# A change to a kernel

A Trainium2 kernel in raw Bass for eight cores. Each change is traced through the code before it is run; then its result is given, and at the end why.

## The inputs

From the reference program:

~~~python
D_MODEL = 1024
BATCH = 8
SEQ = 2048
DEPTH = 1
DEC_BATCH = 16
DEC_SEQ = 32
CHUNK = 64
D_MIX = D_MODEL
D_CONV = D_MIX // 2
CONV_WIDTH = 31
CONV_BUF = CONV_WIDTH - 1
D_HGRN = D_MIX - D_CONV
HGRN_HEADS = 4
HGRN_DK = D_HGRN // HGRN_HEADS
HGRN_DV = D_HGRN // HGRN_HEADS
D_IN = 2 * D_CONV + 4 * D_HGRN
SPLITS = (D_CONV, 2 * D_CONV, 2 * D_CONV + D_HGRN, 2 * D_CONV + 2 * D_HGRN, 2 * D_CONV + 3 * D_HGRN)
N_MEM = 256
MEM_HEADS = 4
MEM_HEAD_DIM = D_MODEL // MEM_HEADS
D_FF = 2816
EPS = 1e-6
def setup_inputs(seed: int = 0) -> dict:
    key = jax.random.key(seed)
    ks = iter(jax.random.split(key, 40))
    def nrm(shape, scale):
        return jax.random.normal(next(ks), shape, jnp.float32) * scale
    def gain(shape):
        return 1.0 + nrm(shape, 0.02)
    return {
        'x_prompt': nrm((BATCH, SEQ, D_MODEL), 1.0),
        'x_sample': nrm((DEC_BATCH, DEC_SEQ, D_MODEL), 1.0),
        'mem_prompt': nrm((BATCH, N_MEM, D_MODEL), 1.0),
        'state_conv': nrm((DEPTH, DEC_BATCH, CONV_BUF, D_CONV), 0.5),
        'state_hgrn': nrm((DEPTH, DEC_BATCH, HGRN_HEADS, HGRN_DK, HGRN_DV), 0.5),
        'cache_mem_k': nrm((DEPTH, DEC_BATCH, N_MEM, MEM_HEADS, MEM_HEAD_DIM), 1.0),
        'cache_mem_v': nrm((DEPTH, DEC_BATCH, N_MEM, MEM_HEADS, MEM_HEAD_DIM), 1.0),
        'ffn1_norm': gain((DEPTH, D_MODEL)),
        'ffn1_w_gate': nrm((DEPTH, D_MODEL, D_FF), D_MODEL ** -0.5),
        'ffn1_w_up': nrm((DEPTH, D_MODEL, D_FF), D_MODEL ** -0.5),
        'ffn1_w_down': nrm((DEPTH, D_FF, D_MODEL), D_FF ** -0.5),
        'mix_norm': gain((DEPTH, D_MODEL)),
        'w_in': nrm((DEPTH, D_MODEL, D_IN), D_MODEL ** -0.5),
        'conv_dw': nrm((DEPTH, CONV_WIDTH, D_CONV), CONV_WIDTH ** -0.5),
        'conv_dw_b': nrm((DEPTH, D_CONV), 0.02),
        'conv_ln_g': gain((DEPTH, D_CONV)),
        'conv_ln_b': nrm((DEPTH, D_CONV), 0.02),
        'hgrn_lb': nrm((DEPTH + 1, D_HGRN), 0.1),
        'hgrn_norm': gain((DEPTH, HGRN_HEADS, HGRN_DV)),
        'w_out': nrm((DEPTH, D_MIX, D_MODEL), D_MIX ** -0.5),
        'mem_norm': gain((DEPTH, D_MODEL)),
        'mem_wk': nrm((DEPTH, D_MODEL, D_MODEL), D_MODEL ** -0.5),
        'mem_wv': nrm((DEPTH, D_MODEL, D_MODEL), D_MODEL ** -0.5),
        'xattn_norm': gain((DEPTH, D_MODEL)),
        'xattn_wq': nrm((DEPTH, D_MODEL, D_MODEL), D_MODEL ** -0.5),
        'xattn_wo': nrm((DEPTH, D_MODEL, D_MODEL), D_MODEL ** -0.5),
        'ffn2_norm': gain((DEPTH, D_MODEL)),
        'ffn2_w_gate': nrm((DEPTH, D_MODEL, D_FF), D_MODEL ** -0.5),
        'ffn2_w_up': nrm((DEPTH, D_MODEL, D_FF), D_MODEL ** -0.5),
        'ffn2_w_down': nrm((DEPTH, D_FF, D_MODEL), D_FF ** -0.5),
        'final_norm': gain((D_MODEL,)),
    }
~~~

## The kernel

This version passes the check below. Parts that the changes do not touch are left out, as marked.

~~~python
import numpy as np
from contextlib import ExitStack
import concourse.bass as bass
import concourse.mybir as mybir
from concourse.bass_utils import run_bass_kernel_spmd
F32 = mybir.dt.float32
BF16 = mybir.dt.bfloat16
AF = mybir.ActivationFunctionType
ALU = mybir.AluOpType
AX = mybir.AxisListType
D = 1024
KC = 8
# ... lines 13 to 27 left out
class Waits:
# ... lines 29 to 31 left out
    def wait_ge(self, sem, v):
        if v > self.had.get(sem.name, 0):
            self.had[sem.name] = v
            self.e.wait_ge(sem, v)
def rows_of(t):
    return 128 if t < 16 else 64
def build_nc():
# ... lines 39 to 75 left out
    with ExitStack() as st:
        def sb(name, shape, dt):
            return st.enter_context(nc.sbuf_tensor("sb_" + name, list(shape), dt))
        def sem(name):
            return st.enter_context(nc.semaphore(name))
# ... lines 81 to 89 left out
        xnb = [sb(f"xnb{i}", [128, D], BF16) for i in range(2)]
# ... lines 91 to 137 left out
        xgC = [at(8192 * i, f"xgC{i}", [128, KC, 512], BF16) for i in range(2)]
# ... lines 139 to 157 left out
        qk0 = xres[:, 12:14, :].rearrange("p a b -> p (a b)").bitcast(BF16)
        qd = [qk0[:, 0:2048].rearrange("p (h n) -> p h n", h=4), at(50176, "qd1", [128, 4, 512], BF16)]
        kd = [qk0[:, 2048:4096].rearrange("p (h n) -> p h n", h=4), at(54272, "kd1", [128, 4, 512], BF16)]
        xr = [xres[:, 14 + i, :] for i in range(3)]
        xgH = [at(8192 * i, f"xgH{i}", [128, KC, 512], BF16) for i in range(2)]
        fgt = [at(33792 + 2048 * i, f"fgt{i}", [128, 512], F32) for i in range(2)]
        gc = [at(37888 + 2048 * i, f"gc{i}", [128, 512], F32) for i in range(2)]
        eg = at(41984, "eg", [128, 512], F32)
        qs = [at(44032 + 2048 * i, f"qs{i}", [128, 512], F32) for i in range(2)]
        rstP = at(48128, "rstP", [128, 512], F32)
        vtm = [at(58368 + 1024 * i, f"vtm{i}", [128, 512], BF16) for i in range(4)]
        sgh = [at(62464 + 2048 * i, f"sgh{i}", [128, 512], F32) for i in range(4)]
        kdT = [at(70656 + 1024 * i, f"kdT{i}", [128, 512], BF16) for i in range(2)]
        ATm = [at(72704 + 1024 * i, f"ATm{i}", [128, 4, 128], BF16) for i in range(2)]
        Sst = at(74752, "Sst", [128, 4, 128], F32)
        Ut = at(76800, "Ut", [128, 4, 128], F32)
        Sb = [at(78848 + 1024 * i, f"Sb{i}", [128, 4, 128], BF16) for i in range(3)]
        osum = [at(81920 + 32 * i, f"osum{i}", [128, 4], F32) for i in range(2)]
        rso = [at(81984 + 32 * i, f"rso{i}", [128, 4], F32) for i in range(2)]
        ojk = at(82048, "ojk", [128, 512], BF16)
        ymh = [at(83968 + 1024 * i, f"ymh{i}", [128, 512], BF16) for i in range(2)]
        ymhT = [at(86016 + 1024 * i, f"ymhT{i}", [128, 4, 128], BF16) for i in range(2)]
        SS = [at(88064 + 2048 * i, f"SS{i}", [128, 4, 128], F32) for i in range(2)]
        SbS = [at(92160 + 1024 * i, f"SbS{i}", [128, 4, 128], BF16) for i in range(2)]
        wq = at(TO, "wq", [128, KC, D], BF16)
        wo = at(TO + 16384, "wo", [128, KC, D], BF16)
        tri64 = at(TL, "tri64", [128, 128], F32)
        tri32 = at(TL + 512, "tri32", [64, 64], F32)
        rstS = at(TO + 32768, "rstS", [128, 256], F32)
        KT = [at(0, "KT0", [128, KC, NMEM], BF16), at(50176, "KT1", [128, KC, NMEM], BF16), at(54272, "KT2", [128, KC, NMEM], BF16)]
        Vt = [at(4096, "Vt0", [128, 2, D], BF16), at(58368, "Vt1", [128, 2, D], BF16), at(62464, "Vt2", [128, 2, D], BF16)]
        xgA = [at(33792 + 8192 * i, f"xgA{i}", [128, KC, 512], BF16) for i in range(2)]
        xgAS = at(24576, "xgAS", [128, KC, 64], BF16)
        qT = [at(8192 + 8192 * i, f"qT{i}", [128, KC, 512], BF16) for i in range(2)]
        qTS = at(25600, "qTS", [128, KC, 64], BF16)
        PnT = [at(26624 + 2048 * i, f"PnT{i}", [128, 8, 128], BF16) for i in range(2)]
        Pf = [at(66560 + 4096 * i, f"Pf{i}", [128, 4, NMEM], F32) for i in range(2)]
        Pn = [at(74752 + 2048 * i, f"Pn{i}", [128, 4, NMEM], BF16) for i in range(2)]
        oT = [at(78848 + 2048 * i, f"oT{i}", [128, KC, 128], BF16) for i in range(2)]
        mx = at(TL + 1024, "mx", [128, 8], F32)
        nmx = at(TL + 1056, "nmx", [128, 8], F32)
        rsum = at(TL + 1088, "rsum", [128, 8], F32)
        rrec = at(TL + 1120, "rrec", [128, 8], F32)
        BF, B1, B2, B3, B4, B5, B6, B7 = banks("t", [("T", BF16), ("a", F32), ("b", F32), ("c", F32), ("d", F32),
                                                   ("e", F32), ("f", F32), ("g", F32)])
        B0 = BF[:, :].bitcast(F32)
        B4b = B4[:, :].bitcast(BF16)
        GBANK = [B1, B2, B3]
        pg, pu, pd = [B1, B2], [B3, B4], [B5, B6, B7]
        l_idf = sem("l_idf"); l_xt = [sem(f"l_xt{i}") for i in range(4)]; l_x = [sem(f"l_x{i}") for i in range(5)]; l_gb = sem("l_gb")
        l_wga = sem("l_wga"); l_wua = sem("l_wua")
        l_wg = [sem(f"l_wg{i}") for i in range(2)]
        l_wu = [sem(f"l_wu{i}") for i in range(2)]
        l_wd = [sem(f"l_wd{i}") for i in range(2)]
        l_mem = sem("l_mem"); l_wkv = sem("l_wkv"); l_ck = sem("l_ck")
        l_wl = sem("l_wl"); l_sm = sem("l_sm"); l_ch = sem("l_ch")
        l_winc = sem("l_winc"); l_ub = [sem("l_ub0"), sem("l_ub1")]; l_ubS = sem("l_ubS")
        l_win = [sem(f"l_win{i}") for i in range(4)]; l_wout = sem("l_wout"); l_wog = [sem(f"l_wog{i}") for i in range(3)]
        l_xg = [sem("l_xg0"), sem("l_xg1")]; l_xr = [sem(f"l_xr{i}") for i in range(3)]
        l_rst = sem("l_rst"); l_tri = sem("l_tri"); l_S = sem("l_S")
        l_wq = sem("l_wq"); l_wo = sem("l_wo"); l_kv0 = sem("l_kv0"); l_kvs = sem("l_kvs"); l_cvs = sem("l_cvs")
        l_x2 = [sem(f"l_x2{i}") for i in range(4)]
        t_kvo = [sem("t_kvo0"), sem("t_kvo1")]; t_kv = sem("t_kv")
        t_x1 = [sem(f"t_x1{i}") for i in range(5)]; t_xg = [sem("t_xg0"), sem("t_xg1")]
        t_cvo = sem("t_cvo"); t_x2 = sem("t_x2"); t_S = sem("t_S"); t_y = [sem(f"t_y{i}") for i in range(4)]
        s_sq = sem("s_sq"); s_mh = sem("s_mh"); s_ms = sem("s_ms"); s_rs = sem("s_rs")
        s_xn = sem("s_xn"); s_xT = sem("s_xT"); s_xTc = sem("s_xTc"); s_idb = sem("s_idb")
        s_pg = sem("s_pg"); s_pu = sem("s_pu"); s_pd = sem("s_pd"); s_sg = sem("s_sg"); s_h = sem("s_h"); s_xa = sem("s_xa")
        s_kvd = sem("s_kvd"); s_kve = sem("s_kve"); s_toep = sem("s_toep")
        s_cv = sem("s_cv"); s_cg = sem("s_cg"); s_tn = sem("s_tn"); s_cu = sem("s_cu"); s_cue = sem("s_cue")
        s_hz = sem("s_hz"); s_hp = sem("s_hp"); s_hc = sem("s_hc"); s_halo = sem("s_halo")
        s_cvu = sem("s_cvu"); s_acc = sem("s_acc"); s_bs = sem("s_bs"); s_bg = sem("s_bg"); s_lr = sem("s_lr")
        s_yh = sem("s_yh"); s_yT = sem("s_yT"); s_ymc = sem("s_ymc"); s_cop = sem("s_cop"); s_cvo = sem("s_cvo")
        s_lb = sem("s_lb"); s_fc = sem("s_fc"); s_wog = sem("s_wog"); s_SbS = sem("s_SbS")
        s_grp = sem("s_grp"); s_vc = sem("s_vc"); s_gt = sem("s_gt"); s_qs = sem("s_qs")
        s_tf = sem("s_tf"); s_f = sem("s_f"); s_lf = sem("s_lf"); s_gc = sem("s_gc")
        s_eg = sem("s_eg"); s_egn = sem("s_egn"); s_egl = sem("s_egl"); s_qd = sem("s_qd"); s_kd = sem("s_kd")
        s_kT = sem("s_kT"); s_kTc = sem("s_kTc"); s_AT = sem("s_AT"); s_ATm = sem("s_ATm"); s_P = sem("s_P")
        s_U = sem("s_U"); s_S = sem("s_S"); s_Sb = sem("s_Sb"); s_o = sem("s_o"); s_osq = sem("s_osq"); s_rso = sem("s_rso")
        s_yy = sem("s_yy"); s_hT = sem("s_hT"); s_hTc = sem("s_hTc"); s_res = sem("s_res")
        s_qc = sem("s_qc"); s_sc = sem("s_sc"); s_mx = sem("s_mx"); s_nmx = sem("s_nmx")
        s_ex = sem("s_ex"); s_rr = sem("s_rr"); s_Pn = sem("s_Pn"); s_pt = sem("s_pt"); s_PTc = sem("s_PTc")
        s_pv = sem("s_pv"); s_oT = sem("s_oT"); s_ares = sem("s_ares")
        s_y = sem("s_y")
        ITEMS = [(gi, b) for gi in range(len(FG)) for b in range(5)]
        NI = len(ITEMS)
        U = [0]
        DN = [0]
        for gi_, b_ in ITEMS:
            U.append(U[-1] + FG[gi_][1])
            DN.append(DN[-1] + 2 * len(FT[b_]))
        XA = DN[-1]
        UA = U[-1]
        WARM = (120, 40)
        KVS = {7: 0, 8: 1, 9: 2, 10: 3, 12: 4, 13: 5, 14: 6, 15: 7, 16: 8, 17: 9, 19: 10, 20: 11, 22: 12, 23: 13}
        TOEP = {17: [6], 18: [7], 19: [8], 20: [9], 21: [10], 22: [11], 23: [12],
                24: [0, 1], 25: [2, 3], 26: [4, 5], 27: [13, 14], 28: [15]}
        AQS = {14: (0, 1, 2), 15: (3, 4, 5), 16: (6, 7)}
        GSEQ = []
        for u_ in range(-7, 17):
            if 0 <= u_ + 3 <= 16:
                GSEQ += [("v", u_ + 3), ("g", u_ + 3)]
            if 0 <= u_ + 7 <= 16:
                GSEQ += [("q", u_ + 7), ("f", u_ + 7)]
            GSEQ += [("aq", c_) for c_ in AQS.get(u_, ())]
            if 0 <= u_ <= 16:
                GSEQ += [("out", 2 * u_), ("out", 2 * u_ + 1)]
        QPLAN = {0: [(1, 0), (1, 1), (1, 2)], 1: [(1, 3), (1, 4), (1, 5)], 2: [(1, 6), (1, 7)]}
        for a_ in range(3, 15):
            b_ = 2 + (a_ - 3) // 4
            QPLAN[a_] = [(b_, 2 * ((a_ - 3) % 4)), (b_, 2 * ((a_ - 3) % 4) + 1)]
        for a_ in range(-1, 18):
            GSEQ += [("aq", 8 * b_ + c_) for b_, c_ in QPLAN.get(a_, [])]
            if 1 <= a_:
                GSEQ += [("wo", 2 * (a_ - 1)), ("wo", 2 * (a_ - 1) + 1)]
        GPOS = {kg: i for i, kg in enumerate(GSEQ)}
        def made(kind, m):
            return GPOS[(kind, m)] + 1
        ANORM = {-1: [6, 7], 1: [8, 9], 2: [10, 11], 3: [12], 4: [13], 5: [14], 6: [15], 7: [16]}
        def heads_done(b):
            return 4 * b + 4 if b < 4 else 17
        def head_cols(i):
            return 512 if i < 16 else 256
        def sp(e):
            w = Waits(e)
            def gain(n, src):
                w.wait_ge(s_xn, n)
                e.dma_start(out=gb[:], in_=src.partition_broadcast(128)).then_inc(l_gb, 16)
            e.dma_start(out=idf[:], in_=ident_d).then_inc(l_idf, 16)
            for t in range(4):
                e.dma_start(out=xres[:, t, :], in_=x_in[t * 128:(t + 1) * 128, :]).then_inc(l_xt[t], 16)
                if t == 0:
                    gain(0, n_ffn1)
            for g in range(1, 4):
                if g == 1:
                    w.wait_ge(l_wg[0], 16)
                    for t in range(4):
                        w.wait_ge(s_xn, t + 1)
                        e.dma_start(out=xres[:, 4 + t, :], in_=x_in[512 + t * 128:640 + t * 128, :]).then_inc(l_xt[t], 16)
                    continue
                w.wait_ge(l_xt[3], 32)
                if g == 3:
                    w.wait_ge(l_x[2], 16)
                e.dma_start(out=xres[:, 4 * g:4 * g + 4, :],
                            in_=x_in[g * 512:(g + 1) * 512, :].rearrange("(t p) d -> p t d", p=128)).then_inc(l_x[g], 16)
            e.dma_start(out=xres[0:64, 16, :], in_=x_in[2048:2112, :]).then_inc(l_x[4], 16)
            w.wait_ge(l_wd[1], 16)
            e.dma_start(out=memt[:], in_=mem_in.rearrange("(t p) d -> p t d", p=128)).then_inc(l_mem, 16)
            for tt, dd in ((lb2, lb2_d), (gn, gn_d)):
                e.dma_start(out=tt[:], in_=dd).then_inc(l_sm, 16)
            for tt, dd in ((clg, clg_d), (clb, clb_d)):
                e.dma_start(out=tt[:], in_=dd).then_inc(l_sm, 16)
            gain(NBMEM, n_mem)
            gain(NBMIX, n_mix)
            for s in range(4):
                mt, dh = s // 2, s % 2
                w.wait_ge(s_kve, s + 1)
                e.dma_start(out=mv_out[mt * 128:(mt + 1) * 128, dh * 512:(dh + 1) * 512], in_=kvo[s % 2][:]).then_inc(t_kvo[s % 2], 16)
            e.dma_start(out=v0d, in_=kb[:]).then_inc(t_kv, 16)
            for s in range(4, 8):
                mt, dh = (s - 4) // 2, s % 2
                w.wait_ge(s_kve, s + 1)
                e.dma_start(out=mk_out[mt * 128:(mt + 1) * 128, dh * 512:(dh + 1) * 512], in_=kvo[s % 2][:]).then_inc(t_kvo[s % 2], 16)
            for i in range(3):
                w.wait_ge(s_kve, 10 + 2 * i)
                e.dma_start(out=ktd[i], in_=ktst[:]).then_inc(t_kv, 16)
            for b in range(4):
# ... lines 325 to 336 left out
            def xg_store(b):
                w.wait_ge(s_xTc, NBMIX + 4 * b + 4)
                e.dma_start(out=xnd[b], in_=xgC[b % 2][:]).then_inc(t_xg[b % 2], 16)
# ... lines 340 to 433 left out
            for t in range(NT):
                w.wait_ge(s_y, t + 1)
# ... lines 436 to 619 left out
        def pe(e):
            w = Waits(e)
            def norm_T(n, rows=128):
# ... lines 623 to 625 left out
                for k in range(KC):
                    mm = e.transpose(out=BF[:, k * 128:k * 128 + rows], in_=xnb[n % 2][0:rows, k * 128:(k + 1) * 128],
# ... lines 628 to 776 left out
            def pairs(b, ccs):
                n = MN[b]
                xg = xgC[b % 2] if b < 4 else xgS
# ... lines 780 to 863 left out
                    if had == "v":
                        w.wait_ge(s_vc, hm + 1)
                    if had == "g":
                        w.wait_ge(s_gt, hm + 1)
                    if had == "q":
                        w.wait_ge(s_qs, hm + 1)
                    if had == "f":
                        w.wait_ge(s_tf, hm + 1)
                    if had == "out":
                        w.wait_ge(s_res, hm + 1)
                    if had == "aq":
                        w.wait_ge(s_qc, hm + 1)
                    if had == "wo":
                        w.wait_ge(s_ares, hm + 1)
                return GBANK[k % 3]
            def h_tokens(kind, part, t):
                b = t // 4
                rows = rows_of(t)
                bank = group_bank(kind, t)
                w.wait_ge(l_win[part], 16)
                if b < 4:
                    w.wait_ge(l_xg[b % 2], 16 * (b // 2 + 1))
                for k in range(KC):
                    lhs = xgH[b % 2][:, k, (t % 4) * 128:(t % 4) * 128 + 128] if b < 4 else xgS[:, k, :]
                    mm = e.matmul(bank[0:rows, :], lhsT=lhs, rhs=win[part][:, k, :], start=(k == 0), stop=(k == KC - 1))
                mm.then_inc(s_grp, 1)
            def h_head(kind, part, i):
                b, h = i // 4, i % 4
                bank = group_bank(kind, i)
                w.wait_ge(l_win[part], 16)
                if b < 4:
                    w.wait_ge(l_xg[b % 2], 16 * (b // 2 + 1))
                    for k in range(KC):
                        mm = e.matmul(bank[:, :], lhsT=win[part][:, k, h * 128:(h + 1) * 128], rhs=xgH[b % 2][:, k, :],
                                      start=(k == 0), stop=(k == KC - 1))
                else:
                    w.wait_ge(s_xTc, NBMIX + NT)
                    for hh in range(4):
                        for k in range(KC):
                            mm = e.matmul(bank[:, hh * 64:(hh + 1) * 64], lhsT=win[part][:, k, hh * 128:(hh + 1) * 128],
                                          rhs=xgS[:, k, :], start=(k == 0), stop=(k == KC - 1))
                mm.then_inc(s_grp, 1)
            def k_T(t):
                b, lo, rows = t // 4, (t % 4) * 128, rows_of(t)
                w.wait_ge(s_kd, heads_done(b))
                w.wait_ge(s_kTc, t)
                w.wait_ge(s_cvo, 3)
                for h in range(4):
                    mm = e.transpose(out=B4b[0:rows, h * 128:(h + 1) * 128], in_=kd[b % 2][:, h, lo:lo + rows], identity=idb[:])
                mm.then_inc(s_kT, 1)
            def h_scores(t):
                b, lo, rows = t // 4, (t % 4) * 128, rows_of(t)
                w.wait_ge(s_qd, heads_done(b))
                w.wait_ge(s_acc, 20)
                w.wait_ge(s_ATm, t)
                for h in range(4):
                    mm = e.matmul(B5[0:rows, h * 128:h * 128 + rows], lhsT=kd[b % 2][:, h, lo:lo + rows],
                                  rhs=qd[b % 2][:, h, lo:lo + rows], start=True, stop=True)
                mm.then_inc(s_AT, 1)
            def h_state(t, c):
                cl = 64 if t < 16 else 32
                w.wait_ge(s_kTc, t + 1)
                w.wait_ge(s_vc, t + 1)
                w.wait_ge(s_U, 2 * t + c)
                for h in range(4):
                    mm = e.matmul(B6[:, h * 128:(h + 1) * 128], lhsT=kdT[t % 2][c * cl:(c + 1) * cl, h * 128:(h + 1) * 128],
                                  rhs=vtm[t % 4][c * cl:(c + 1) * cl, h * 128:(h + 1) * 128], start=True, stop=True)
                mm.then_inc(s_P, 1)
            def h_o(t):
                b, lo, rows = t // 4, (t % 4) * 128, rows_of(t)
                cl = rows // 2
                w.wait_ge(s_ATm, t + 1)
                w.wait_ge(s_yy, t)
                w.wait_ge(s_ymc, 20)
                if t < 16:
                    w.wait_ge(s_hz, 4)
                    w.wait_ge(s_Sb, 2 * t + 1)
                    Sc = (Sb[(2 * t) % 3], Sb[(2 * t + 1) % 3])
                else:
                    w.wait_ge(s_SbS, 2)
                    Sc = SbS
                for h in range(4):
                    e.matmul(B7[0:rows, h * 128:(h + 1) * 128], lhsT=ATm[t % 2][0:rows, h, 0:rows],
                             rhs=vtm[t % 4][0:rows, h * 128:(h + 1) * 128], start=True, stop=False)
                    for c in range(2):
                        mm = e.matmul(B7[c * cl:(c + 1) * cl, h * 128:(h + 1) * 128],
                                      lhsT=qd[b % 2][:, h, lo + c * cl:lo + (c + 1) * cl], rhs=Sc[c][:, h, :],
                                      start=False, stop=True)
                mm.then_inc(s_o, 1)
            def h_yT(u, norms):
                rows = rows_of(u)
                w.wait_ge(s_yy, u + 1)
                w.wait_ge(s_hTc, u)
                w.wait_ge(s_xTc, norms)
                for h in range(4):
                    mm = e.transpose(out=BF[:, h * 128:h * 128 + rows], in_=ymh[u % 2][0:rows, h * 128:(h + 1) * 128],
                                     identity=idb[0:rows, 0:rows])
                mm.then_inc(s_hT, 1)
            def h_out(u, dh):
                rows = rows_of(u)
                bank = group_bank("out", 2 * u + dh)
                w.wait_ge(l_wout, 16)
                w.wait_ge(s_wog, 4)
                w.wait_ge(s_ymc, 16 if u < 16 else 20)
                for c in range(4):
                    e.matmul(bank[0:rows, :], lhsT=ymc[:, c, u * 128:u * 128 + rows], rhs=wout[:, c, dh * 512:(dh + 1) * 512],
                             start=(c == 0), stop=False)
                w.wait_ge(s_hTc, u + 1)
                for c in range(4):
                    mm = e.matmul(bank[0:rows, :], lhsT=ymhT[u % 2][:, c, 0:rows], rhs=wout[:, 4 + c, dh * 512:(dh + 1) * 512],
                                  start=False, stop=(c == 3))
                mm.then_inc(s_grp, 1)
            def attn_q(b, c):
                n = MN[b]
                xg = xgA[b % 2] if b < 4 else xgAS
                bank = group_bank("aq", 8 * b + c)
                w.wait_ge(l_wq, 16)
                w.wait_ge(s_xTc, NBATT + min(NT, 4 * b + 4))
                for k in range(KC):
                    mm = e.matmul(bank[:, 0:n], lhsT=wq[:, k, c * 128:(c + 1) * 128], rhs=xg[:, k, 0:n],
                                  start=(k == 0), stop=(k == KC - 1))
                mm.then_inc(s_grp, 1)
            def h_slot(u):
                t = u + 1
                i = u + 7
                tile = 0 <= t <= 16
                aq = list(AQS.get(u, ()))
                if tile:
                    k_T(t)
                    h_scores(t)
                if 0 <= u + 3 <= 16:
                    h_tokens("v", 2, u + 3)
                if tile and aq:
                    attn_q(0, aq.pop(0))
                if tile:
                    h_state(t, 0)
                if 0 <= u + 3 <= 16:
                    h_tokens("g", 3, u + 3)
                if tile and aq:
                    attn_q(0, aq.pop(0))
                if tile:
                    h_state(t, 1)
                if u >= 0:
                    h_yT(u, 36 if u <= 12 else 38 if u == 13 else 40)
                if i <= 16:
                    h_head("q", 0, i)
                    h_head("f", 1, i)
                for c in aq:
                    attn_q(0, c)
                if tile:
                    h_o(t)
                if u == 16:
                    w.wait_ge(s_hTc, 17)
                    norm_T(NBATT + 4)
                if u >= 0:
                    h_out(u, 0)
                    if u in (12, 13):
                        norm_T(NBATT + 2 * (u - 12))
                    if u == 16:
                        norm_T(NBATT + 5)
                    h_out(u, 1)
                    if u in (12, 13):
                        norm_T(NBATT + 2 * (u - 12) + 1)
            def scores(a):
                lc, rows, b = (a % 4) * 128, rows_of(a), a // 4
                w.wait_ge(s_qc, 8 * b + 8)
                w.wait_ge(l_kv0, 32)
                w.wait_ge(s_kTc, 17)
                w.wait_ge(s_ATm, 17)
                w.wait_ge(s_ex, 4 * a)
                if a == 16:
# ... lines 1035 to 1174 left out
        def act(e):
# ... lines 1176 to 1201 left out
            def ffn(p):
# ... lines 1203 to 1219 left out
                for i, (gi, b) in enumerate(ITEMS):
                    n = FB[b][1]
                    nxt = FT[b + 1] if gi == 0 and b < 4 else []
                    for fi in range(FG[gi][1]):
                        u = p * UA + U[i] + fi
                        w.wait_ge(s_pg, u + 1)
                        w.wait_ge(s_h, u - 1)
                        e.activation(out=sg[u % 2][:, 0:n], in_=pg[u % 2][:, 0:n], func=AF.Silu).then_inc(s_sg, 1)
                        for j in ((0, 1), (2, 3), (), ())[fi] if p == 1 or i > 0 else ((), (0, 1), (2,), ())[fi]:
                            if j < len(nxt):
                                sq(nxt[j])
                        if p == 0 and i == 0 and fi == 3:
                            cp(4)
                            cp(5)
                            sq(7)
                            cp(6)
                            cp(7)
                        for j in ((), (0,), (1,), (2, 3))[fi] if p == 1 or i > 1 else () if i == 0 else ((), (), (0, 1), (2, 3))[fi]:
                            if j < len(nxt):
                                cp(nxt[j])
                        if p == 0 and i == 27:
                            w.wait_ge(s_xa, DN[25] + 2 * fi + 2)
                            square(NBMIX + fi, fi)
                        if p == 0 and i == 28 and fi >= 1:
                            norm_copy(NBMIX + fi - 1, xgC[0][:, :, (fi - 1) * 128:fi * 128])
                        if p == 0 and i == 29 and fi == 0:
                            norm_copy(NBMIX + 3, xgC[0][:, :, 384:512])
                    if p == 0 and i == 4:
                        w.wait_ge(l_mem, 16)
                        for mt in range(2):
                            w.wait_ge(s_sq, NBMEM + mt)
                            e.activation(out=sqj[:], in_=memt[:, mt, :], func=AF.Square, scale=1.0 / 32.0,
                                         accum_out=mss[:, mt:mt + 1]).then_inc(s_sq, 1)
                    if p == 0 and i - 1 in (5, 6):
                        norm_copy(NBMEM + i - 6, mnT[:, :, (i - 6) * 128:(i - 5) * 128])
                    if p == 0 and i - 1 in KVS:
                        kv_evict(KVS[i - 1])
                    if p == 0 and i == 29:
                        w.wait_ge(s_xa, DN[27])
                        for t in range(4, 8):
                            square(NBMIX + t, t)
                    if p == 1 and i > 25:
                        final_squares(i - 1)
                if p == 1:
                    final_squares(NI - 1)
            def final_squares(i):
                for k, t in enumerate(FT[ITEMS[i][1]]):
                    w.wait_ge(s_xa, XA + DN[i] + 2 * k + 2)
                    square(NBFIN + t, t)
            def tanh_gate(b, cc):
                i, n = 4 * b + cc, MN[b]
                w.wait_ge(s_cg, i + 1)
                if i >= 2:
                    w.wait_ge(s_cu, i - 1)
                if i >= 14:
                    w.wait_ge(s_cue, i - 13)
                e.activation(out=tnc[i % 2][:, 0:n], in_=(B3, B4)[i % 2][:, 0:n], func=AF.Tanh, scale=0.5).then_inc(s_tn, 1)
            def mix_copy(t):
                b, lo = t // 4, (t % 4) * 128
                if b < 4:
                    if b >= 2:
                        w.wait_ge(t_xg[b % 2], 16)
                    norm_copy(NBMIX + t, xgC[b % 2][:, :, lo:lo + 128])
                else:
                    norm_copy(NBMIX + t, xgS[:], 64)
            def ymc_out(b, cc):
                w.wait_ge(s_yT, 4 * b + cc + 1)
                w.wait_ge(l_sm, 64)
                e.activation(out=ymc[:, cc, 512 * b:512 * b + 512], in_=B7[:, :], func=AF.Silu,
                             bias=clb[:, cc:cc + 1], scale=clg[:, cc:cc + 1]).then_inc(s_ymc, 1)
            def ymc_sample():
                w.wait_ge(s_yT, 17)
                for cc in range(4):
                    e.activation(out=ymc[:, cc, 2048:2112], in_=B7[:, cc * 64:(cc + 1) * 64], func=AF.Silu,
                                 bias=clb[:, cc:cc + 1], scale=clg[:, cc:cc + 1]).then_inc(s_ymc, 1)
            def conv_slot(b):
                def sq(cc):
                    t = 4 * b + 8 + cc
                    if t < NT:
                        w.wait_ge(s_xa, XA)
                        square(NBMIX + t, t)
                def cp(cc):
                    t = 4 * b + 4 + cc
                    if t < NT:
                        mix_copy(t)
                for cc in range(4):
                    tanh_gate(b, cc)
                    cp(cc)
                    sq(cc)
                if b == 2:
                    for cc in range(4):
                        ymc_out(0, cc)
            def cvo_copy(k):
                w.wait_ge(s_cop, k + 1)
                w.wait_ge(t_cvo, 16 * k)
                w.wait_ge(s_hp, 1)
                e.activation(out=cvo[:], in_=B4[0:30, :], func=AF.Copy, scale=0.5).then_inc(s_cvo, 1)
            def state_copy(t, c):
                w.wait_ge(s_hz, 4)
                w.wait_ge(s_S, 2 * t + 1 + c)
                if c == 0 and t >= 1:
                    w.wait_ge(s_o, t)
                e.copy(out=Sb[(2 * t + 1 + c) % 3][:], in_=Sst[:]).then_inc(s_Sb, 1)
            def h_slot(u):
                t = u + 1
                i7, i6, i5 = u + 7, u + 6, u + 5
                aq = list(AQS.get(u, ()))
                if 0 <= t <= 16:
                    rows = rows_of(t)
                    w.wait_ge(s_kT, t + 1)
                    if t >= 2:
                        w.wait_ge(s_P, 2 * t - 2)
                    e.copy(out=kdT[t % 2][0:rows, :], in_=B4b[0:rows, 0:512]).then_inc(s_kTc, 1)
                if 0 <= i6 <= 16:
                    n = head_cols(i6)
                    w.wait_ge(s_f, i6 + 1)
                    w.wait_ge(s_kd, i6 - 1)
                    e.activation(out=gc[i6 % 2][:, 0:n], in_=fgt[i6 % 2][:, 0:n], func=AF.Ln).then_inc(s_lf, 1)
                if 0 <= i5 <= 16:
                    n = head_cols(i5)
                    w.wait_ge(s_gc, i5 + 1)
                    w.wait_ge(s_egl, i5)
                    w.wait_ge(s_qd, i5)
                    e.activation(out=eg[:, 0:n], in_=gc[i5 % 2][:, 0:n], func=AF.Exp).then_inc(s_eg, 1)
                    w.wait_ge(s_eg, i5 + 1)
                    e.activation(out=gc[i5 % 2][:, 0:n], in_=gc[i5 % 2][:, 0:n], func=AF.Exp, scale=-1.0).then_inc(s_egn, 1)
                if aq and t <= 16:
                    q_copy(0, aq.pop(0))
                if 0 <= u + 3 <= 16:
                    v, rows = u + 3, rows_of(u + 3)
                    vb = GBANK[GPOS[("v", v)] % 3]
                    w.wait_ge(s_grp, made("v", v))
                    if v >= 4:
                        w.wait_ge(s_o, v - 3)
                        w.wait_ge(s_P, 2 * (v - 3))
                    e.copy(out=vtm[v % 4][0:rows, :], in_=vb[0:rows, :]).then_inc(s_vc, 1)
                if 9 <= u and t <= 15:
                    state_copy(t, 0)
                if 0 <= u + 3 <= 16:
                    gbk = GBANK[GPOS[("g", v)] % 3]
                    w.wait_ge(s_grp, made("g", v))
                    if v >= 4:
                        w.wait_ge(s_yy, v - 3)
                    e.activation(out=sgh[v % 4][0:rows, :], in_=gbk[0:rows, :], func=AF.Silu).then_inc(s_gt, 1)
                if u == -3:
                    ymc_out(2, 3)
                if u == -2:
                    ymc_out(3, 3)
                    cvo_copy(1)
                if aq and t <= 16:
                    q_copy(0, aq.pop(0))
                if 0 <= t <= 15 and u < 9:
                    state_copy(t, 0)
                if 0 <= i7 <= 16:
                    n = head_cols(i7)
                    qb = GBANK[GPOS[("q", i7)] % 3]
                    w.wait_ge(s_grp, made("q", i7))
                    w.wait_ge(s_qd, i7 - 1)
                    e.activation(out=qs[i7 % 2][:, 0:n], in_=qb[:, 0:n], func=AF.Silu).then_inc(s_qs, 1)
                if 0 <= t <= 15:
                    state_copy(t, 1)
                if 0 <= i7 <= 16:
                    fb = GBANK[GPOS[("f", i7)] % 3]
                    w.wait_ge(s_grp, made("f", i7))
                    w.wait_ge(s_kd, i7 - 1)
                    e.activation(out=fgt[i7 % 2][:, 0:n], in_=fb[:, 0:n], func=AF.Tanh, scale=0.5).then_inc(s_tf, 1)
                for c in aq:
                    q_copy(0, c)
# ... lines 1388 to 1508 left out
        def dve(e):
            w = Waits(e)
            def norm_scale(n, t, gains):
# ... lines 1512 to 1515 left out
                e.scalar_tensor_tensor(out=xnb[n % 2][0:rows, :], in0=xres[0:rows, t, :], scalar=rstd[0:rows, t:t + 1], in1=gb[0:rows, :],
# ... lines 1517 to 1527 left out
            def ffn(p):
# ... lines 1529 to 1538 left out
                def hidden(i):
# ... lines 1540 to 1558 left out
                    if p == 0 and i in (5, 6):
# ... lines 1560 to 1564 left out
                        e.scalar_tensor_tensor(out=xnb[n % 2][:], in0=memt[:, mt, :], scalar=mrs[:, mt:mt + 1], in1=gb[:],
                                               op0=ALU.mult, op1=ALU.mult).then_inc(s_xn, 1)
                def final_scale(i, k):
                    tl = FT[ITEMS[i][1]]
                    if k < len(tl):
# ... lines 1570 to 1575 left out
                        e.scalar_tensor_tensor(out=yb[t % 4][0:rows, :], in0=xres[0:rows, t, :], scalar=rstd[0:rows, t:t + 1], in1=gb[0:rows, :],
                                               op0=ALU.mult, op1=ALU.mult).then_inc(s_y, 1)
# ... lines 1578 to 2003 left out
~~~

## The check

Each version is built for the chip and then run in the instruction-level simulator with its race detector on. The run must end, and the outputs must be finite and agree with the reference within bounds. A version can fail by a data race, a semaphore race, a deadlock, NaN or inf, wrong values, a read of memory that it has not written, or a refusal by the build. The simulator fills memory that was never written with NaN and refuses most reads of bytes that still belong to an earlier tile.

## Change 1, to the kernel above

~~~diff
--- before.py
+++ after.py
@@ -238,7 +238,7 @@
         s_qc = sem("s_qc"); s_sc = sem("s_sc"); s_mx = sem("s_mx"); s_nmx = sem("s_nmx")
         s_ex = sem("s_ex"); s_rr = sem("s_rr"); s_Pn = sem("s_Pn"); s_pt = sem("s_pt"); s_PTc = sem("s_PTc")
         s_pv = sem("s_pv"); s_oT = sem("s_oT"); s_ares = sem("s_ares")
-        s_y = sem("s_y")
+        s_y = sem("s_y"); l_tt = sem("l_tt")
         ITEMS = [(gi, b) for gi in range(len(FG)) for b in range(5)]
         NI = len(ITEMS)
         U = [0]
@@ -1302,6 +1302,8 @@
                     t = 4 * b + 4 + cc
                     if t < NT:
                         mix_copy(t)
+                    if t == 8:
+                        e.dma_start_transpose(out=xgC[0][:, :, 0:128], in_=xnb[0][:, :]).then_inc(l_tt, 16)
                 for cc in range(4):
                     tanh_gate(b, cc)
                     cp(cc)
~~~

### Trace

1. Hunks in order.
 - Semaphore line: adds `l_tt = sem("l_tt")`.
 - `cp(cc)` in ACT's `conv_slot(b)`: when `t == 8`, ACT issues `e.dma_start_transpose(out=xgC[0][:, :, 0:128], in_=xnb[0][:, :]).then_inc(l_tt, 16)`. It reads SBUF `xnb[0]` and writes the first 128 columns of all 8 chunks of `xgC[0]`. No PSUM bank is touched.

2. Is there room for `l_tt`? The printed declarations total 152 names, counting lists by length, and the new one makes 153. The core has 256 semaphores, of which some are reserved. The omitted lines may declare others, but nothing printed points to exhaustion. Nothing printed waits on `l_tt`: its only printed uses are its declaration and this increment. So no wait can be met by wrong increments, and none can block on it.

3. When does the branch fire? `t = 4 * b + 4 + cc`. For b=0 the values are 4..7. For b=1, cc=0 the value is 8. For b=2 they are 12..15, and b=3 starts at 16. It fires once, just after `mix_copy(8)` and before ACT's `sq(0)` in the same trip.

4. Is the operand legal? `xnb[0]` is `[128, D]` BF16, so elements are two bytes and 128 partitions is a multiple of 16. The issuer is ACT, an HWDGE engine, and the destination is SBUF. The output is 128 × 8 × 128 and the input 128 × 1024, so the counts agree, with output `[p, k, n]` as the natural image of input `[n, k*128+p]`. The chunk step of 512 BF16 is 1024 bytes; `xgC[0]` sits at offset 0 of its region, whose base is not printed. The constraints on the Trainium skill's DMA page (two-byte dtype, partition multiple of 16, SBUF target, HWDGE) are met. How the builder treats a three-dimensional output is not printed, so a small chance of refusal stays open.

5. Which norm does `xnb[0]` hold? `h_yT` waits `s_xTc` for 36 before the attention norms, and `h_head` uses `NBMIX + NT` for all mix norms. With 17 tiles this gives `NBMIX` = 19. Tile 8 is norm 27, and `norm_scale` writes `xnb[n % 2]`, which is `xnb[1]`. The buffer named in the DMA holds norm 26 (tile 7) or, once DVE moves on, norm 28 (tile 9). So even a perfectly timed transfer puts the wrong tile into the columns of tile 8.

6. Is the DMA's read of `xnb[0]` ordered with its writers? Norm 28 is written by DVE: `e.scalar_tensor_tensor(out=xnb[n % 2][0:rows, :], ...)`. Its waits are in omitted lines. No printed wait names the new `l_tt`, and the passing code had no DMA reader of `xnb`, so any existing wait covers PE's `norm_T` reading. After `mix_copy(8)` the PE transposes of norm 26 are long done, since `norm_T(27)` follows it on PE. DVE can therefore write norm 28 while the DMA is still reading. Nothing closes this suspicion: it is a race between a DMA read and a DVE write.

7. Is the DMA's write of `xgC[0]` ordered? `mix_copy(8)` waits `t_xg[0]` for 16, so the earlier store of block 0 is finished. It then runs `norm_copy(NBMIX + 8, xgC[0][:, :, 0:128])` on ACT, writing the same bytes. The DMA follows with no wait on that copy's `s_xTc` increment. The DMA runs on the SDMA engines while the ACT instruction may still be in flight; issue order is not completion. The two writes are unordered.

8. What of the readers? `xg_store(2)` on SP waits `w.wait_ge(s_xTc, NBMIX + 4 * b + 4)`, that is 31, and reads all of `xgC[0]` into `xnd[2]`. `s_xTc` comes from the norm copies, not from the DMA. PE's `pairs(2, ...)` takes `xg = xgC[0]`; its waits are omitted, but a wait on `l_tt` cannot be among them as the change adds none. Both readers can overlap the DMA's write. The Trainium skill's DMA page says that only the full completion increment shows that data landed, and no one waits for it here. This does not close.

9. Could transposes interfere with each other? The single new stream has no printed rival transpose, so that hazard does not arise from the printed lines. There is no deadlock: the DMA only increments.

10. Weighing. Races come first: ACT's copy against the DMA write, the DMA write against SP and PE reads, and the DMA read against DVE's next write. They follow from missing waits on every schedule. Wrong values from norm 26 or 28 in tile 8's columns would come next if the detector were silent. A refusal over the output's shape is a smaller possibility. The forecast is a data race.

Verdict before the run: it fails with a data race (chance of passing: 2 in 100).

### Result

The version failed with a data race.

~~~text
RaceCondition: Single-core race (core 0)
WRITE(sb_xgC0) without proper synchronization with prior op WRITE(sb_xgC0) which is Activation instruction #196, but this WRITE is only synchronized with Activation instructions through #193. The current op is SDMA packets on HWDGE queue of Activation (qActDynamicHW) engines 0,1,2,3,4,5,6,7,8,9,10,11,12,13,14,15 (#0 on engine 0).
Prior Instruction I-11693 : ACT TensorCopy out=[dt.bfloat16@sb_xgC0_set:[[4096, 128], [512, 8], [1, 128]]] in=[dt.bfloat16@ps_tT_set:[[1024, 128], [1, 1024]]]  update:S[s_xTc]++1
Current Instruction I-11694 : ACT DmaTransposeAnt out=[dt.bfloat16@sb_xgC0_set:[[4096, 128], [512, 8], [1, 128]]] in=[dt.bfloat16@sb_xnb0_set:[[1024, 128], [1, 1024]]] tile_src_rows=16 tile_src_cols=128  update:S[l_tt]+=16
~~~

## Trying a fix

Step 7 found it: I-11694's write of `sb_xgC0` follows I-11693, Activation #196, but is synchronized only through #193. The repair tried here supplies that `s_xTc` wait, step 5's source `xnb[1]`, and `l_tt` waits for steps 6 and 8, on ACT before later `s_xTc` increments and on DVE.

~~~diff
--- before.py
+++ after.py
@@ -1304,5 +1304,7 @@
                         mix_copy(t)
                     if t == 8:
-                        e.dma_start_transpose(out=xgC[0][:, :, 0:128], in_=xnb[0][:, :]).then_inc(l_tt, 16)
+                        w.wait_ge(s_xTc, NBMIX + 9)
+                        e.dma_start_transpose(out=xgC[0][:, :, 0:128], in_=xnb[(NBMIX + 8) % 2][:, :]).then_inc(l_tt, 16)
+                        w.wait_ge(l_tt, 16)
                 for cc in range(4):
                     tanh_gate(b, cc)
@@ -1512,4 +1514,6 @@
             w = Waits(e)
             def norm_scale(n, t, gains):
+                if n == NBMIX + 10:
+                    w.wait_ge(l_tt, 16)
                 rows = rows_of(t)
                 w.wait_ge(s_rs, n + 1)
~~~

The copy is complete at count 28, before the DMA starts. ACT then holds until all 16 increments land, so count 31, which `xg_store(2)` awaits, follows the DMA; `pairs(2)` likely waits the same. DVE cannot refill `xnb[1]` early. Two risks remain: the DVE wait could close a cycle through left-out gate work, and the transpose's block order might differ from `[p, k, n]`. Both look less likely than a pass. Chance of passing: 80 in 100.

The patched version passed the check.

The run confirms that the added waits order the transfer and that the layout `[p, k, n]` gives values within bounds; the patched version was not run on a chip. The patch cures the fault and keeps the transpose with its source corrected. It gives up the overlap of the transfer with ACT's following work. A wait in each reader could replace ACT's hold. No wait was tested alone, and the one on DVE and the reading of `pairs(2)` rest on left-out lines.

## Why change 1 failed

The rule is on the Trainium skill's PSUM and DMA pages: the sequencer waits for earlier engine instructions to be dispatched, not completed, and the transfer itself runs on the SDMA engines. Before the change no printed DMA wrote those columns behind the copy, and `xg_store` waits for `s_xTc`.

A chip could be harmed too. In the failing version the DMA reads `xnb[0]`, so a neighbouring tile's data can land in tile 8's columns, and the printed store does not wait for it. That effect is not run.

The trace in hindsight. The forecast was right, and step 7 decided it: it names the same two writes, of `norm_copy` and the DMA, as the message.

Recounted and holding: 152 printed semaphores and 153 with `l_tt`; one firing, at b=1, cc=0; norm 19 + 8 = 27 in `xnb[1]`; the store's wait is 31.

Step 4's doubt about the shape is settled. The builder emitted the three-dimensional output in the failing version, and the patched version, whose last printed write to those columns is the transpose, passed on values.

The further races of steps 6 and 8, and step 5's wrong tile, are not named by the message and were not run alone; the patched version mends them together. Step 6's account of DVE's waits, step 8's of the waits in `pairs`, and step 9's absence of a rival transpose rest partly on left-out lines.

To carry over. When a DMA is added on an engine's queue after a compute instruction of that engine that touches the same SBUF bytes, and at least one of the two writes them, check that a wait or an explicit drain before the DMA covers that instruction's completion, a wait through its own semaphore or one ordered after it. Check also that later readers and writers of the destination, and the next compute instruction that writes the source, are ordered after the DMA's full completion count.
